# A change to a kernel

A Trainium2 kernel in Tile. Each change is traced through the code before it is run; then its result is given, and at the end why.

## The reference

~~~python
import math
import jax, jax.numpy as jnp
from jax import lax
import numpy as np
D_MODEL = 2048
BATCH = 1
SEQ = 256
DEPTH = 1
GLA_HEADS = 4
GLA_KEY_DIM = D_MODEL // 2
GLA_VAL_DIM = D_MODEL
GLA_HEAD_K = GLA_KEY_DIM // GLA_HEADS
GLA_HEAD_V = GLA_VAL_DIM // GLA_HEADS
GK_RANK = 16
GATE_LOGIT_NORMALIZER = 16.0
GLA_CHUNK = 64
DIFF_HEAD_DIM = 64
DIFF_HEADS = D_MODEL // (2 * DIFF_HEAD_DIM)
DIFF_QK_DIM = DIFF_HEADS * 2 * DIFF_HEAD_DIM
DIFF_VAL_DIM = DIFF_HEADS * 2 * DIFF_HEAD_DIM
Q_BLOCK = 128
SPLIT_SIZES = (
    GLA_KEY_DIM,
    GLA_KEY_DIM,
    GLA_VAL_DIM,
    GLA_VAL_DIM,
    GK_RANK,
    DIFF_QK_DIM,
    DIFF_QK_DIM,
    DIFF_VAL_DIM,
    DIFF_VAL_DIM,
    D_MODEL,
    D_MODEL,
)
N_IN = 4 * GLA_KEY_DIM // 2 + 2 * GLA_VAL_DIM + GK_RANK + 2 * DIFF_QK_DIM + 2 * DIFF_VAL_DIM + 2 * D_MODEL
EPS = 1e-6
kernel_name = "gla_diffattn_gated_hybrid"
def rmsnorm(x, g):
    xf = x.astype(jnp.float32)
    y = xf * lax.rsqrt(jnp.mean(xf * xf, axis=-1, keepdims=True) + EPS) * g.astype(jnp.float32)
    return y.astype(x.dtype)
def gla_chunked(q, k, v, gk):
    B, S, H, dk = q.shape
    dv = v.shape[-1]
    n = S // GLA_CHUNK
    def to_chunks(t):
        return t.reshape(B, n, GLA_CHUNK, H, t.shape[-1]).transpose(1, 0, 3, 2, 4)
    qc, kc, vc, gc = to_chunks(q * (dk ** -0.5)), to_chunks(k), to_chunks(v), to_chunks(gk)
    causal = jnp.tril(jnp.ones((GLA_CHUNK, GLA_CHUNK), dtype=bool))
    def step(state, inp):
        qi, ki, vi, gi = inp
        b = jnp.cumsum(gi, axis=-2)
        o_inter = jnp.einsum('bhtk,bhkv->bhtv', qi * jnp.exp(b), state)
        rel = b[:, :, :, None, :] - b[:, :, None, :, :]
        decay = jnp.exp(jnp.where(causal[:, :, None], rel, -jnp.inf))
        scores = jnp.einsum('bhtk,bhsk,bhtsk->bhts', qi, ki, decay)
        o = o_inter + jnp.einsum('bhts,bhsv->bhtv', scores, vi)
        b_last = b[:, :, -1:, :]
        state = jnp.exp(b_last[:, :, 0, :])[..., None] * state + jnp.einsum(
            'bhck,bhcv->bhkv', ki * jnp.exp(b_last - b), vi)
        return state, o
    state0 = jnp.zeros((B, H, dk, dv), jnp.float32)
    _, o = lax.scan(step, state0, (qc, kc, vc, gc))
    return o.transpose(1, 0, 3, 2, 4).reshape(B, S, H, dv)
def diff_attention(q, k, v, lam):
    B, S, H, _, d = q.shape
    nb = S // Q_BLOCK
    qb = (q * (d ** -0.5)).reshape(B, nb, Q_BLOCK, H, 2, d).transpose(1, 0, 2, 3, 4, 5)
    kpos = jnp.arange(S)
    def block(args):
        qi, i = args
        s = jnp.einsum('bqhmd,bkhmd->bhmqk', qi, k).astype(jnp.float32)
        qpos = i * Q_BLOCK + jnp.arange(Q_BLOCK)
        mask = kpos[None, :] <= qpos[:, None]
        p = jax.nn.softmax(jnp.where(mask, s, -jnp.inf), axis=-1)
        w = p[:, :, 0] - lam * p[:, :, 1]
        return jnp.einsum('bhqk,bkhv->bqhv', w.astype(v.dtype), v)
    o = lax.map(block, (qb, jnp.arange(nb)))
    return o.transpose(1, 0, 2, 3, 4).reshape(B, S, H, 2 * d)
def setup_inputs(seed: int = 0) -> dict:
    key = jax.random.key(seed)
    ks = jax.random.split(key, 13)
    f32 = jnp.float32
    x = jax.random.normal(ks[0], (BATCH, SEQ, D_MODEL), f32)
    pre_norm_g = 1.0 + 0.02 * jax.random.normal(ks[1], (DEPTH, D_MODEL), f32)
    post_norm_g = 1.0 + 0.02 * jax.random.normal(ks[2], (DEPTH, D_MODEL), f32)
    w_in = jax.random.normal(ks[3], (DEPTH, D_MODEL, N_IN), f32) * D_MODEL ** -0.5
    gla_gk_w2 = jax.random.normal(ks[4], (DEPTH, GK_RANK, GLA_KEY_DIM), f32) * GK_RANK ** -0.5
    gla_gk_b = 0.1 * jax.random.normal(ks[5], (DEPTH, GLA_KEY_DIM), f32)
    gla_norm_g = 1.0 + 0.02 * jax.random.normal(ks[6], (DEPTH, GLA_HEAD_V), f32)
    diff_lambda = 0.1 * jax.random.normal(ks[7], (DEPTH, 4, DIFF_HEAD_DIM), f32)
    diff_norm_g = 1.0 + 0.02 * jax.random.normal(ks[8], (DEPTH, 2 * DIFF_HEAD_DIM), f32)
    w_branch_a = jax.random.normal(ks[9], (DEPTH, GLA_VAL_DIM, D_MODEL), f32) * GLA_VAL_DIM ** -0.5
    w_branch_b = jax.random.normal(ks[10], (DEPTH, DIFF_VAL_DIM, D_MODEL), f32) * DIFF_VAL_DIM ** -0.5
    w_out = jax.random.normal(ks[11], (DEPTH, D_MODEL, D_MODEL), f32) * D_MODEL ** -0.5
    return {"x": x, "pre_norm_g": pre_norm_g, "post_norm_g": post_norm_g, "w_in": w_in,
            "gla_gk_w2": gla_gk_w2, "gla_gk_b": gla_gk_b, "gla_norm_g": gla_norm_g,
            "diff_lambda": diff_lambda, "diff_norm_g": diff_norm_g,
            "w_branch_a": w_branch_a, "w_branch_b": w_branch_b, "w_out": w_out}
def reference(x, pre_norm_g, post_norm_g, w_in, gla_gk_w2, gla_gk_b, gla_norm_g,
              diff_lambda, diff_norm_g, w_branch_a, w_branch_b, w_out):
    B, S, _ = x.shape
    offsets = list(np.cumsum(SPLIT_SIZES)[:-1])
    for l in range(DEPTH):
        h = rmsnorm(x, pre_norm_g[l])
        proj = h @ w_in[l]
        (a_q, a_k, a_v, a_g, a_lr, b_q, b_k, b_v, b_g, m_a, m_b) = jnp.split(proj, offsets, axis=-1)
        gk = jax.nn.log_sigmoid((a_lr @ gla_gk_w2[l] + gla_gk_b[l]).astype(jnp.float32)) / GATE_LOGIT_NORMALIZER
        o_a = gla_chunked(
            a_q.astype(jnp.float32).reshape(B, S, GLA_HEADS, GLA_HEAD_K),
            a_k.astype(jnp.float32).reshape(B, S, GLA_HEADS, GLA_HEAD_K),
            a_v.astype(jnp.float32).reshape(B, S, GLA_HEADS, GLA_HEAD_V),
            gk.reshape(B, S, GLA_HEADS, GLA_HEAD_K)).astype(h.dtype)
        o_a = rmsnorm(o_a, gla_norm_g[l]).reshape(B, S, GLA_VAL_DIM) * jax.nn.silu(a_g)
        y_a = o_a @ w_branch_a[l]
        lam_init = 0.8 - 0.6 * math.exp(-0.3 * l)
        lq1, lk1, lq2, lk2 = [diff_lambda[l, i].astype(jnp.float32) for i in range(4)]
        lam = jnp.exp(jnp.sum(lq1 * lk1)) - jnp.exp(jnp.sum(lq2 * lk2)) + lam_init
        o_b = diff_attention(
            b_q.reshape(B, S, DIFF_HEADS, 2, DIFF_HEAD_DIM),
            b_k.reshape(B, S, DIFF_HEADS, 2, DIFF_HEAD_DIM),
            b_v.reshape(B, S, DIFF_HEADS, 2 * DIFF_HEAD_DIM), lam)
        o_b = rmsnorm(o_b, diff_norm_g[l]) * (1.0 - lam_init)
        o_b = o_b.reshape(B, S, DIFF_VAL_DIM) * jax.nn.silu(b_g)
        y_b = o_b @ w_branch_b[l]
        merged = jax.nn.sigmoid(m_a) * y_a + jax.nn.sigmoid(m_b) * y_b
        out = merged @ w_out[l]
        x = x + rmsnorm(out, post_norm_g[l])
    return x
_drawn_inputs = setup_inputs
def setup_inputs(seed=0):
    import zlib
    import numpy as np
    out = dict(_drawn_inputs(seed))
    spreads = {}
    factors = {}
    for name, (base, spread) in spreads.items():
        noise = np.random.default_rng([zlib.crc32(name.encode()), seed]).standard_normal(out[name].shape)
        drawn = base * np.exp(spread * noise) if base else spread * noise
        out[name] = __import__('jax').numpy.asarray(drawn.astype(out[name].dtype))
    for name, factor in factors.items():
        out[name] = (out[name] * factor).astype(out[name].dtype)
    return out
~~~

## The kernel

This version passes the check below.

~~~python
from contextlib import ExitStack
import concourse.bass as bass
from concourse import mybir
from concourse._compat import with_exitstack
F32 = mybir.dt.float32
F32R = mybir.dt.float32r
BF16 = mybir.dt.bfloat16
U8 = mybir.dt.uint8
AF = mybir.ActivationFunctionType
ALU = mybir.AluOpType
AX = mybir.AxisListType
P = 128
D = 2048
S = 256
KT = D // P
EPS = 1e-6
LAM_INIT = 0.2
LEVELS = (1, 2, 4, 8, 16, 32, 64)
VG = (416, 416, 416, 416, 400)
RANK = 16
AHEAD = 4
WARM = 11
def chunk_plan():
    plan = []
    at = 0
    for g, n in enumerate(VG):
        lr = RANK if g == 0 else 0
        plan.append((f"v{g}", "tok", "w_in", ([(6144, RANK)] if lr else []) + [(2048 + at, n - lr if lr else n)]))
        at += n - lr
    for hf in range(2):
        for name, base in (("k", 1024), ("q", 0)):
            for c in range(4):
                plan.append((f"{name}{hf}{c}", "chan", "w_in", [(base + 512 * hf + P * c, P)]))
    for g in range(4):
        plan.append((f"ag{g}", "tok", "w_in", [(4096 + 512 * g, 512)]))
    o = 6144 + RANK
    def heads(g):
        plan.append((f"dv{g}", "tok", "w_in", [(o + 4096 + 512 * g, 512)]))
        plan.append((f"bg{g}", "tok", "w_in", [(o + 6144 + 512 * g, 512)]))
        for pair in range(2):
            for n, name in enumerate(("dq", "dk")):
                for c in (2 * pair, 2 * pair + 1):
                    plan.append((f"{name}{g}{c}", "chan", "w_in", [(o + 2048 * n + 512 * g + P * c, P)]))
    def gate(br, f):
        plan.append((f"m{br}{f}", "chan", "w_in", [(o + 8192 + 2048 * br + P * f, P)]))
    def branch(br, f):
        plan.append((f"y{br}{f}", "chan", ("w_branch_a", "w_branch_b")[br], [(P * f, P)]))
    heads(0)
    heads(1)
    for f in range(KT):
        gate(0, f)
        branch(0, f)
    heads(2)
    heads(3)
    for f in range(KT):
        gate(1, f)
    for f in range(KT):
        branch(1, f)
    for g in range(4):
        plan.append((f"o{g}", "tok", "w_out", [(512 * g, 512)]))
    return plan
@with_exitstack
def hybrid_kernel(ctx: ExitStack, tc, xt, xn, preg, postg, w, w2, gkb, glag, lamv, diffg, ident_d, causal_d, lmask_d, out):
    nc = tc.nc
    pe, act, dve, pool, sp = nc.tensor, nc.scalar, nc.vector, nc.gpsimd, nc.sync
    const = ctx.enter_context(tc.tile_pool(name="const", bufs=1))
    wpool = ctx.enter_context(tc.tile_pool(name="wpool", bufs=3))
    big = ctx.enter_context(tc.tile_pool(name="big", bufs=32))
    small = ctx.enter_context(tc.tile_pool(name="small", bufs=2))
    psum = ctx.enter_context(tc.tile_pool(name="psum", bufs=4, space=bass.MemoryType.PSUM))
    count = [0]
    def u(shape, name, dtype=F32):
        count[0] += 1
        return big.tile(shape, dtype, tag="u", name=f"{name}_{count[0]}")
    def sm(shape, name, dtype=F32, bufs=2):
        count[0] += 1
        return small.tile(shape, dtype, tag=name, name=f"{name}_{count[0]}", bufs=bufs)
    def t2(shape, name):
        count[0] += 1
        return small.tile(shape, F32, tag="t2", name=f"{name}_{count[0]}", bufs=8)
    def ps(tag):
        count[0] += 1
        return psum.tile([P, 512], F32, tag=tag, name=f"{tag}_{count[0]}")
    def f32(ap):
        return ap.bitcast(F32)
    plan = chunk_plan()
    halves = []
    off = 0
    for key, kind, _, cols in plan:
        n = sum(c for _, c in cols)
        size = (4 if kind == "tok" else KT) * n
        for _ in range(KT // 4 if kind == "tok" else 1):
            halves += [(key, off, size, 0), (key, off, size, 1)]
            off += size * P
    ready = {}
    emitted = [0]
    raws = {}
    def emit_half():
        j = emitted[0]
        emitted[0] += 1
        key, at, size, h = halves[j]
        if h == 0:
            raws[at] = wpool.tile([P, 2048], F32, tag="raw", name=f"raw_{at}")
        raw = raws[at]
        src = w[at : at + P * size].rearrange("(p n) -> p n", p=P)
        n = size // 2
        fine = 2 if j == 0 else 1
        if h == 0:
            if j < 8:
                load_x(j)
            for a, b in ((0, n // 2), (n // 2, n), (n, size)) if j == 0 else ((0, n), (n, size)) if j < 8 else ((0, size),):
                i = sp.dma_start(raw[:, a:b], src[:, a:b])
                if j < 8:
                    tc.keep_in_program_order(i)
            if j < 8:
                load_x(j + 1)
        if j < 8:
            prep_x(2 * j)
            if j:
                prep_x(2 * j + 1)
        if key == "o3" and j + 1 < len(halves):
            hi_t, lo_t = u([P, 1024], "keep", F32R), u([P, 1024], "keep", F32R)
        else:
            hi_t = wpool.tile([P, 1024], F32R, tag="hi", name=f"hi_{j}")
            lo_t = wpool.tile([P, 1024], F32R, tag="lo", name=f"lo_{j}")
        for i in range(fine):
            a, b = n * i // fine, n * (i + 1) // fine
            r = raw[:, n * h + a : n * h + b]
            act.activation(hi_t[:, a:b], r, AF.Copy)
            dve.tensor_tensor(out=lo_t[:, a:b], in0=r, in1=f32(hi_t[:, a:b]), op=ALU.subtract)
            if j == 0 and i == 0:
                prep_x(1)
        ready[j] = (key, hi_t, lo_t)
    used = [0]
    def take(key):
        j = used[0]
        used[0] += 1
        while emitted[0] < min(j + 1 + AHEAD, len(halves)):
            emit_half()
        name, hi, lo = ready.pop(j)
        assert name == key, (name, key)
        return hi, lo
    xh = [u([P, 4, S], "xh", F32R) for _ in range(4)]
    xl = [u([P, 4, S], "xl", F32R) for _ in range(4)]
    preg_s = const.tile([P, KT], F32, name="preg_s")
    pool.dma_start(preg_s, preg)
    act.preload_act_table_set("natural_log_exp_and_others")
    xraw = [u([P, 4, S], "xraw") for _ in range(4)]
    def load_x(i):
        tc.keep_in_program_order(sp.dma_start(xraw[i // 2][:, 2 * (i % 2) : 2 * (i % 2) + 2, :], xt[:, 2 * i : 2 * i + 2, :]))
    def prep_x(kt):
        i, j = kt // 4, kt % 4
        src = xraw[i][:, j, :]
        g = preg_s[:, kt : kt + 1]
        hi = xh[i][:, j, :]
        act.activation(hi, src, AF.Copy, scale=g)
        dve.scalar_tensor_tensor(out=xl[i][:, j, :], in0=src, scalar=g, in1=f32(hi), op0=ALU.mult, op1=ALU.subtract)
    ssum = t2([P, 512], "ssum")
    def square_x(i):
        src = xraw[i // 2][:, 2 * (i % 2) : 2 * (i % 2) + 2, :].rearrange("p a t -> p (a t)")
        t = t2([P, 512], "xsq") if i else ssum
        act.activation(t, src, AF.Square)
        if i:
            pool.tensor_tensor(out=ssum, in0=ssum, in1=t, op=ALU.add)
    ident = const.tile([P, P], F32, name="ident")
    causal = const.tile([P, 3, P], F32, name="causal")
    lmask = const.tile([P, len(LEVELS) + 2, S], U8, name="lmask")
    w2_raw = u([P, 1024], "w2_raw")
    w2_s = u([P, 1024], "w2_s", F32R)
    pool.memset(w2_raw, 0.0)
    gkb_s = const.tile([P, 8], F32, name="gkb_s")
    glag_s = const.tile([P, 4], F32, name="glag_s")
    diffg_s = const.tile([P, 1], F32, name="diffg_s")
    lam_s = sm([P, 4, 64], "lam_s", bufs=1)
    def load_constants():
        for i in range(4):
            tc.keep_in_program_order(sp.dma_start(w2_raw[32 * i : 32 * i + RANK, :], w2))
        tc.keep_in_program_order(sp.dma_start(ident, ident_d))
        for t, src in ((gkb_s, gkb), (glag_s, glag), (diffg_s, diffg), (causal, causal_d)):
            tc.keep_in_program_order(sp.dma_start(t, src))
        tc.keep_in_program_order(sp.dma_start(lam_s, lamv.partition_broadcast(P)))
        yield
        for n in range(0, len(LEVELS) + 2, 4):
            m = min(4, len(LEVELS) + 2 - n)
            t = u([P, 4, S], "lmask")
            tc.keep_in_program_order(sp.dma_start(t[:, :m, :], lmask_d[:, n : n + m, :]))
            pool.tensor_copy(lmask[:, n : n + m, :], t[:, :m, :])
            yield
    ones = const.tile([P, P], F32, name="ones")
    dve.memset(ones, 1.0)
    warm = ps("bg")
    for _ in range(WARM):
        pe.matmul(warm[:, :P], ones, ones, start=True, stop=True)
    rstd = const.tile([P, 2], F32, name="rstd")
    half_rstd = const.tile([P, 2], F32, name="half_rstd")
    rstd_bc = const.tile([P, S], F32, name="rstd_bc")
    neg_lam = const.tile([P, 1], F32, name="neg_lam")
    neg_half = const.tile([P, 8], F32, name="neg_half")
    pool.memset(neg_half, -0.5)
    def rsqrt(dst, src):
        pool.tensor_tensor(out=dst, in0=src, in1=neg_half[:, : src.free_size()], op=ALU.pow)
    def norm():
        bank = ps("bg")
        for b in range(2):
            for i in range(2):
                c = S * i + P * b
                pe.matmul(bank[:, 2 * b : 2 * b + 2], ssum[:, c : c + P], ones[:, :2], start=i == 0, stop=i == 1)
        tot = sm([P, 2], "ssq2", bufs=1)
        dve.tensor_scalar(out=tot, in0=bank[:, :4].rearrange("p (b i) -> p b i", b=2)[:, :, 0], scalar1=1.0 / D, scalar2=EPS, op0=ALU.mult, op1=ALU.add)
        rsqrt(rstd, tot)
        dve.tensor_scalar(out=half_rstd, in0=rstd, scalar1=0.5, scalar2=None, op0=ALU.mult)
    def norm_row():
        bank = ps("bg")
        for b in range(2):
            diag = sm([P, P], "diag")
            dve.tensor_scalar(out=diag, in0=ident, scalar1=rstd[:, b : b + 1], scalar2=None, op0=ALU.mult)
            pe.matmul(bank[:, P * b : P * b + P], ones, diag, start=True, stop=True)
        dve.tensor_copy(rstd_bc, bank[:, :S])
    def lam():
        prod = sm([P, 2, 64], "lamp", bufs=1)
        for i in range(2):
            dve.tensor_tensor(out=prod[:, i, :], in0=lam_s[:, 2 * i, :], in1=lam_s[:, 2 * i + 1, :], op=ALU.mult)
        dots = sm([P, 2], "lamd", bufs=1)
        dve.tensor_reduce(out=dots, in_=prod, op=ALU.add, axis=AX.X)
        act.activation(dots, dots, AF.Exp)
        dve.tensor_scalar(out=neg_lam, in0=dots[:, 1:2], scalar1=dots[:, 0:1], scalar2=-LAM_INIT, op0=ALU.subtract, op1=ALU.add)
        dve.tensor_scalar(out=diffg_s, in0=diffg_s, scalar1=1.0 - LAM_INIT, scalar2=None, op0=ALU.mult)
    def x_ops(kt):
        return xh[kt // 4][:, kt % 4, :], xl[kt // 4][:, kt % 4, :]
    tasks = []
    DONE = object()
    latest = [None]
    def pump(n=1):
        with tc.issue_after(latest[0]):
            for task in tasks[:n]:
                if next(task, DONE) is DONE:
                    tasks.remove(task)
    def product(out, pairs, first, last):
        for n, (lhs, rhs) in enumerate(pairs):
            i = pe.matmul(out, lhs, rhs, start=first and n == 0, stop=last and n == len(pairs) - 1)
        return i.ins
    def token_major(key, n, ops, step=1):
        banks = [ps("mm"), ps("mm")]
        for q in range(8):
            hi, lo = take(key)
            for j in range(2):
                kt = 2 * q + j
                wh, wl = hi[:, n * j : n * j + n], lo[:, n * j : n * j + n]
                ah, al = ops(kt)
                for b in range(2):
                    t = slice(P * b, P * b + P)
                    latest[0] = product(banks[b][:, :n], ((ah[:, t], wh), (ah[:, t], wl), (al[:, t], wh)), kt == 0, kt == KT - 1)
            if q % 2:
                pump(step)
        return banks
    def channel_major(key, ops):
        o = ps("mm")[:, :S]
        for h in range(2):
            hi, lo = take(key)
            for j in range(8):
                kt = 8 * h + j
                wh, wl = hi[:, P * j : P * j + P], lo[:, P * j : P * j + P]
                ah, al = ops(kt)
                latest[0] = product(o, ((wh, ah), (wh, al), (wl, ah)), kt == 0, kt == KT - 1)
        return o
    def gate(bank, b, dst):
        t = t2([P, 512], "tanh")
        act.activation(t, bank, AF.Tanh, scale=half_rstd[:, b : b + 1])
        dve.scalar_tensor_tensor(out=dst, in0=t, scalar=1.0, in1=bank, op0=ALU.add, op1=ALU.mult)
    def split_out(bank, hi, lo, gain):
        act.activation(hi, bank, AF.Copy, scale=gain)
        dve.scalar_tensor_tensor(out=lo, in0=bank, scalar=gain, in1=f32(hi), op0=ALU.mult, op1=ALU.subtract)
    vh = [u([P, 2, 512], "vh", F32R) for _ in range(4)]
    vl = [u([P, 2, 512], "vl", F32R) for _ in range(4)]
    lr = u([P, 2, P], "lr")
    pool.memset(lr, 0.0)
    gp = [u([P, 2, 4, P], "gp") for _ in range(2)]
    ones_r = const.tile([P, P], F32R, name="ones_r")
    act.activation(ones_r, ones, AF.Copy)
    def forget_gate():
        bank = ps("bg")
        for b in range(2):
            pe.transpose(bank[:, P * b : P * b + P], lr[:, b, :], ident)
        top = t2([P, 512], "lrh").bitcast(F32R)
        lrt = sm([P, S], "lrt", F32R, bufs=1)
        act.activation(top[:, :S], bank[:, :S], AF.Copy)
        for i in (0, 64):
            act.activation(lrt[i : i + 32, :], bank[i : i + 32, :S], AF.Copy)
            r = slice(i + 32, i + 64)
            dve.tensor_tensor(out=lrt[r, :], in0=bank[r, :S], in1=f32(top[r, :S]), op=ALU.subtract)
        top = u([P, 1024], "w2h", F32R)
        r = slice(64, P)
        act.activation(w2_s[:64, :], w2_raw[:64, :], AF.Copy)
        act.activation(top[r, :], w2_raw[r, :], AF.Copy)
        dve.tensor_tensor(out=w2_s[r, :], in0=w2_raw[r, :], in1=f32(top[r, :]), op=ALU.subtract)
        yield
        for hf in range(2):
            for c in range(2):
                bank = ps("bg")
                for i in range(2):
                    ct = 4 * hf + 2 * c + i
                    o = bank[:, S * i : S * i + S]
                    pe.matmul(o, w2_s[:, P * ct : P * ct + P], lrt, start=True, stop=True)
                for i in range(2):
                    ct = 4 * hf + 2 * c + i
                    act.activation(gp[hf][:, :, 2 * c + i, :], bank[:, S * i : S * i + S].rearrange("p (b t) -> p b t", b=2), AF.Identity, bias=gkb_s[:, ct : ct + 1])
            yield
        e = [u([P, 1024], "e") for _ in range(2)]
        z = [t.rearrange("p b c t -> p (b c t)") for t in gp]
        for hf in range(2):
            act.activation(e[hf], z[hf], AF.Abs)
            yield
            act.activation(e[hf], e[hf], AF.Exp, scale=-1.0)
            yield
        for hf in range(2):
            act.activation(e[hf], e[hf], AF.Ln, bias=1.0)
        for hf in range(2):
            yield
            dve.scalar_tensor_tensor(out=z[hf], in0=z[hf], scalar=0.0, in1=e[hf], op0=ALU.min, op1=ALU.subtract)
    def evacuate(start, banks, n, lo):
        c0 = start
        while lo < n:
            h, c = c0 // 512, c0 % 512
            m = min(n - lo, 512 - c)
            for b in range(2):
                src, r = banks[b][:, lo : lo + m], rstd[:, b : b + 1]
                hi = vh[h][:, b, c : c + m]
                act.activation(hi, src, AF.Copy, scale=r)
                dve.scalar_tensor_tensor(out=vl[h][:, b, c : c + m], in0=src, scalar=r, in1=f32(hi), op0=ALU.mult, op1=ALU.subtract)
            lo += m
            c0 += m
    def first_group(banks):
        for i in range(8):
            square_x(i)
            if i == 3:
                yield
        yield
        norm()
        for b in range(2):
            for i in range(4):
                act.activation(lr[:, b, 32 * i : 32 * i + RANK], banks[b][:, :RANK], AF.Copy, scale=rstd[:, b : b + 1])
        evacuate(0, banks, VG[0], RANK)
        yield
    start = VG[0] - RANK
    for g, n in enumerate(VG):
        banks = token_major(f"v{g}", n, x_ops)
        if g == 0:
            tasks.append(first_group(banks))
            tasks.append(load_constants())
            continue
        evacuate(start, banks, n, 0)
        start += n
        if g == 2:
            with tc.issue_after(latest[0]):
                norm_row()
            lam()
            tasks.append(forget_gate())
    att = [None, None]
    def view(t, off, *dims):
        base = t[:, 0:1] if len(t.shape) == 2 else t.rearrange("p a b c -> p (a b c)")[:, 0:1]
        return bass.AP(base.tensor, base.offset + off, [list(base.ap[0])] + [list(d) for d in dims])
    def gla_scores(hf, q, k):
        pre = gp[hf]
        suf = u([P, 2, 4, P], "suf")
        aall = u([P, 3, 2, P], "att")
        a = aall[:, :2]
        ah, al = u([P, 3, 2, P], "ath", F32R), u([P, 3, 2, P], "atl", F32R)
        att[hf] = ah, al
        flat3 = "p a h t -> p (a h t)"
        es, eh, el = aall.rearrange(flat3), ah.rearrange(flat3), al.rearrange(flat3)
        pairs = "p (g i t) -> p g i t"
        def add_pairs(dst, src, n):
            dst = dst.rearrange("p (g t) -> p g t", t=n)
            src = src.rearrange(pairs, i=2, t=n)
            pool.tensor_tensor(out=dst, in0=src[:, :, 0, :], in1=src[:, :, 1, :], op=ALU.add)
        pool.tensor_tensor(out=suf, in0=q, in1=k, op=ALU.mult)
        add_pairs(es[:, :512], suf.rearrange("p b c t -> p (b c t)"), P)
        pool.memset(suf, 0.0)
        yield
        for n, m in enumerate(LEVELS):
            segs = 256 // m
            late = ((512 - m, 2), (2 * m, segs), (1, m))
            early = ((512 + m, 2), (2 * m, segs), (1, m))
            xq = t2([P, 512], "xq")
            xqv = xq.rearrange("p (b s m) -> p b s m", b=2, m=m)
            if m > 1:
                xk = t2([P, 512], "xk")
                xkv = view(xk, 0, (m, 2), (2 * m, segs), (1, m))
            act.activation(xqv, view(pre, m, *late), AF.Exp, scale=1.0 / 16.0)
            dve.tensor_tensor(out=xqv, in0=xqv, in1=view(q, m, *late), op=ALU.mult)
            if m == 1:
                pool.tensor_tensor(out=xqv, in0=xqv, in1=view(k, 0, *early), op=ALU.mult)
                add_pairs(es[:, 512:], xq, 64)
                act.activation(eh, es, AF.Copy)
                dve.tensor_tensor(out=el, in0=es, in1=f32(eh), op=ALU.subtract)
                pool.memset(a, 0.0)
            else:
                act.activation(xkv, view(suf, 0, *early), AF.Exp, scale=1.0 / 16.0)
                dve.tensor_tensor(out=xkv, in0=xkv, in1=view(k, 0, *early), op=ALU.mult)
            dve.tensor_tensor(out=view(suf, 0, *early), in0=view(suf, 0, *early), in1=view(pre, 2 * m - 1, (513 - 2 * m, 2), (2 * m, segs), (0, m)), op=ALU.add)
            dve.tensor_tensor(out=view(pre, m, *late), in0=view(pre, m, *late), in1=view(pre, m - 1, (513, 2), (2 * m, segs), (0, m)), op=ALU.add)
            yield
            bank = ps("bg")
            if m == 1:
                yield
                full = ps("bg")
                for o, c in ((full, slice(0, 512)), (bank[:, :S], slice(512, 768))):
                    pe.matmul(o, ones_r, eh[:, c], start=True, stop=False)
                    pe.matmul(o, ones_r, el[:, c], start=False, stop=True)
                dve.copy_predicated(a.rearrange("p b h t -> p (b h t)"), lmask[:, 7:9, :].rearrange("p a t -> p (a t)"), full)
            else:
                for h in range(2):
                    o = bank[:, :S].rearrange("p (b h t) -> p b h t", b=2, h=2)[:, :, h, :]
                    for i in range(2):
                        c = 2 * h + i
                        pe.matmul(o, xk[:, P * c : P * c + P], xq.rearrange("p (b c t) -> p b c t", b=2, c=4)[:, :, c, :], start=i == 0, stop=i == 1)
            dims = ((256 - m, 2), (2 * m, P // m), (1, m))
            dve.copy_predicated(view(aall, m, *dims), lmask[:, n, :].rearrange("p (b s m) -> p b s m", b=2, m=m), bank[:, :S].rearrange("p (b s m) -> p b s m", b=2, m=m))
            yield
        xq = t2([P, 512], "xq")
        xk = t2([P, 512], "xk")
        flat = "p c t -> p (c t)"
        act.activation(xq, pre[:, 1].rearrange(flat), AF.Exp, scale=1.0 / 16.0)
        dve.tensor_tensor(out=xq, in0=xq, in1=q[:, 1].rearrange(flat), op=ALU.mult)
        act.activation(xk, suf[:, 0].rearrange(flat), AF.Exp, scale=1.0 / 16.0)
        dve.tensor_tensor(out=xk, in0=xk, in1=k[:, 0].rearrange(flat), op=ALU.mult)
        yield
        bank = ps("bg")
        for h in range(2):
            for i in range(2):
                c = slice(P * (2 * h + i), P * (2 * h + i) + P)
                pe.matmul(bank[:, P * h : P * h + P], xk[:, c], xq[:, c], start=i == 0, stop=i == 1)
        act.activation(aall[:, 2].rearrange(flat), bank[:, :S], AF.Copy)
        act.activation(ah, aall, AF.Copy)
        dve.tensor_tensor(out=al, in0=aall, in1=f32(ah), op=ALU.subtract)
        yield
    for hf in range(2):
        ts = {}
        for name in ("k", "q"):
            ts[name] = u([P, 2, 4, P], name)
            for c in range(4):
                o = channel_major(f"{name}{hf}{c}", x_ops).rearrange("p (b t) -> p b t", b=2)
                bc = rstd_bc.rearrange("p (b t) -> p b t", b=2)
                if name == "k":
                    dve.tensor_tensor(out=ts[name][:, :, c, :], in0=o, in1=bc, op=ALU.mult)
                else:
                    dve.scalar_tensor_tensor(out=ts[name][:, :, c, :], in0=o, scalar=1.0 / 16.0, in1=bc, op0=ALU.mult, op1=ALU.mult)
                pump(1)
        tasks.append(gla_scores(hf, ts["q"], ts["k"]))
    oah = [u([P, 2, 2, S], "oah", F32R) for _ in range(4)]
    oal = [u([P, 2, 2, S], "oal", F32R) for _ in range(4)]
    def gla_out(hf, gates):
        og = []
        for h in range(2):
            (ah, al), xh_, xl_ = att[hf], vh[2 * hf + h], vl[2 * hf + h]
            banks = [ps("bg"), ps("bg")]
            trio = lambda i, b: ((ah[:, i, h, :], xh_[:, b, :]), (ah[:, i, h, :], xl_[:, b, :]), (al[:, i, h, :], xh_[:, b, :]))
            product(banks[0], trio(0, 0), True, True)
            product(banks[1], trio(2, 0), True, False)
            product(banks[1], trio(1, 1), False, True)
            ssq = sm([P, 2], "gssq")
            junk = sm([P, 512], "junk", BF16, bufs=1)
            for b in range(2):
                act.activation(junk, banks[b], AF.Square, accum_out=ssq[:, b : b + 1])
            dve.tensor_scalar(out=ssq, in0=ssq, scalar1=1.0 / 512.0, scalar2=EPS, op0=ALU.mult, op1=ALU.add)
            rsqrt(ssq, ssq)
            dve.tensor_tensor(out=ssq, in0=ssq, in1=half_rstd, op=ALU.mult)
            o = gates[h]
            for b in range(2):
                dve.scalar_tensor_tensor(out=o[:, b, :], in0=banks[b], scalar=ssq[:, b : b + 1], in1=o[:, b, :], op0=ALU.mult, op1=ALU.mult)
            og.append(o)
            yield
        for j in range(4):
            bank = ps("bg")
            for h in range(2):
                for b in range(2):
                    pe.transpose(bank[:, P * (2 * h + b) : P * (2 * h + b) + P], og[h][:, b, P * j : P * j + P], ident)
            i = 2 * hf + j // 2
            hi = oah[i][:, j % 2].rearrange("p h t -> p (h t)")
            lo = oal[i][:, j % 2].rearrange("p h t -> p (h t)")
            split_out(bank, hi, lo, glag_s[:, j : j + 1])
            if j % 2:
                yield
        finished.append(hf)
    finished = []
    gates = []
    for g in range(4):
        banks = token_major(f"ag{g}", 512, x_ops, 1)
        t = u([P, 2, 512], "ua")
        for b in range(2):
            gate(banks[b], b, t[:, b, :])
        gates.append(t)
        if g % 2:
            tasks.append(gla_out(g // 2, gates[g - 1 :]))
    obh, obl = [], []
    def diff_split(tq, tk, q2, kh, kl):
        for m in range(2):
            own, other = slice(64 * m, 64 * m + 64), slice(64 - 64 * m, P - 64 * m)
            act.activation(q2[own, m], tq[own], AF.Copy)
            dve.tensor_tensor(out=q2[other, m], in0=tq[own], in1=f32(q2[own, m]), op=ALU.subtract)
            act.activation(kh[own, m], tk[own], AF.Copy)
            act.activation(kh[other, m], tk[own], AF.Copy)
            dve.tensor_tensor(out=kl[own], in0=tk[own], in1=f32(kh[own, m]), op=ALU.subtract)
        yield
    def diff_pair(g, pair, q2, kh, kl, vv, uu):
        oh, ol = obh[g], obl[g]
        cm = causal.rearrange("p a t -> p (a t)")
        cuts = ((0, P), (P, 3 * P))
        yield
        for h in (2 * pair, 2 * pair + 1):
            i2 = h % 2
            prob = [t2([P, 384], f"prob{m}") for m in range(2)]
            mx = sm([P, 4], "mx", bufs=3)
            z = sm([P, 4], "z", bufs=3)
            banks = [ps("bg"), ps("bg")]
            for b in range(2):
                lo, up = cuts[b]
                t, n = slice(P * b, P * b + P), up - lo
                for m in range(2):
                    pe.matmul(banks[m][:, lo:up], q2[:, m, i2, t], kh[:, m, i2, :n], start=True, stop=False)
                for m in range(2):
                    r = slice(64 * m, 64 * m + 64)
                    pe.matmul(banks[m][:, lo:up], q2[r, m, i2, t], kl[r, i2, :n], start=False, stop=True)
            for m in range(2):
                for b in range(2):
                    lo, up = cuts[b]
                    dve.tensor_tensor_reduce(out=prob[m][:, lo:up], in0=banks[m][:, lo:up], in1=cm[:, lo:up], scale=1.0, scalar=-3e38, op0=ALU.add, op1=ALU.max, accum_out=mx[:, 2 * m + b : 2 * m + b + 1])
            dve.tensor_scalar(out=mx, in0=mx, scalar1=-0.125, scalar2=None, op0=ALU.mult)
            for m in range(2):
                for b in range(2):
                    lo, up = cuts[b]
                    i = 2 * m + b
                    act.activation(prob[m][:, lo:up], prob[m][:, lo:up], AF.Exp, scale=0.125, bias=mx[:, i : i + 1], accum_out=z[:, i : i + 1])
            yield
            c = sm([P, 2], "c", bufs=2)
            dve.reciprocal(out=c, in_=z[:, 2:4])
            dve.scalar_tensor_tensor(out=c, in0=z[:, 0:2], scalar=neg_lam, in1=c, op0=ALU.mult, op1=ALU.mult)
            for b in range(2):
                lo, up = cuts[b]
                dve.scalar_tensor_tensor(out=prob[0][:, lo:up], in0=prob[1][:, lo:up], scalar=c[:, b : b + 1], in1=prob[0][:, lo:up], op0=ALU.mult, op1=ALU.add)
            yield
            bank = ps("bg")
            for i in range(3):
                pe.transpose(bank[:, P * i : P * i + P], prob[0][:, P * i : P * i + P], ident)
            wt = t2([P, 384], "wt")
            act.activation(wt, bank[:, :384], AF.Copy)
            yield
            if h % 2 == 0:
                og = t2([P, 2, 2, P], "ogb")
            bank = ps("bg")
            hv = slice(P * h, P * h + P)
            pe.matmul(bank[:, :P], wt[:, :P], vv[:, 0, hv], start=True, stop=True)
            pe.matmul(bank[:, P : 2 * P], wt[:, P : 2 * P], vv[:, 0, hv], start=True, stop=False)
            pe.matmul(bank[:, P : 2 * P], wt[:, 2 * P :], vv[:, 1, hv], start=False, stop=True)
            ssq = sm([P, 2], "dssq", bufs=2)
            junk = sm([P, P], "junkd", BF16, bufs=1)
            for b in range(2):
                act.activation(junk, bank[:, P * b : P * b + P], AF.Square, accum_out=ssq[:, b : b + 1])
            e = sm([P, 2], "de", bufs=2)
            dve.scalar_tensor_tensor(out=e, in0=z[:, 0:2], scalar=EPS, in1=z[:, 0:2], op0=ALU.mult, op1=ALU.mult)
            dve.scalar_tensor_tensor(out=e, in0=ssq, scalar=1.0 / 128.0, in1=e, op0=ALU.mult, op1=ALU.add)
            rsqrt(e, e)
            dve.tensor_tensor(out=e, in0=e, in1=half_rstd, op=ALU.mult)
            for b in range(2):
                dve.scalar_tensor_tensor(out=og[:, h % 2, b, :], in0=bank[:, P * b : P * b + P], scalar=e[:, b : b + 1], in1=uu[:, b, hv], op0=ALU.mult, op1=ALU.mult)
            yield
        bank = ps("bg")
        for i in range(2):
            for b in range(2):
                pe.transpose(bank[:, P * (2 * i + b) : P * (2 * i + b) + P], og[:, i, b, :], ident)
        hi = oh[:, 2 * pair : 2 * pair + 2, :].rearrange("p h t -> p (h t)")
        lo = ol[:, 2 * pair : 2 * pair + 2, :].rearrange("p h t -> p (h t)")
        split_out(bank, hi, lo, diffg_s)
        yield
    def diff_heads(g):
        banks = token_major(f"dv{g}", 512, x_ops, 1)
        vv = u([P, 2, 512], "dv")
        for b in range(2):
            act.activation(vv[:, b, :], banks[b], AF.Copy, scale=rstd[:, b : b + 1])
        banks = token_major(f"bg{g}", 512, x_ops, 1)
        uu = u([P, 2, 512], "ub")
        for b in range(2):
            gate(banks[b], b, uu[:, b, :])
        obh.append(u([P, 4, S], "obh", F32R))
        obl.append(u([P, 4, S], "obl", F32R))
        for pair in range(2):
            ts = []
            for name in ("dq", "dk"):
                t = t2([P, 2, S], name)
                for c in range(2):
                    o = channel_major(f"{name}{g}{2 * pair + c}", x_ops)
                    dve.tensor_tensor(out=t[:, c, :], in0=o, in1=rstd_bc, op=ALU.mult)
                    pump(1)
                ts.append(t)
            parts = u([P, 2, 2, S], "q2", F32R), u([P, 2, 2, S], "kh", F32R), u([P, 2, S], "kl", F32R)
            tasks.insert(0, diff_split(*ts, *parts))
            tasks.append(diff_pair(g, pair, *parts, vv, uu))
    def a_ops(kt):
        h, j = kt // 4, kt % 4
        i = 2 * (h // 2) + j // 2
        return oah[i][:, j % 2, h % 2, :], oal[i][:, j % 2, h % 2, :]
    def b_ops(kt):
        return obh[kt // 4][:, kt % 4, :], obl[kt // 4][:, kt % 4, :]
    def merge_gate(br, f, dst):
        o = channel_major(f"m{br}{f}", x_ops)
        dve.tensor_tensor(out=dst, in0=o, in1=rstd_bc, op=ALU.mult)
        act.activation(dst, dst, AF.Tanh, scale=0.5)
    diff_heads(0)
    diff_heads(1)
    while len(finished) < 2:
        pump()
    part = [u([P, 4, S], "part") for _ in range(4)]
    for f in range(KT):
        t = sm([P, S], "mgate", bufs=3)
        merge_gate(0, f, t)
        pump(1)
        o = channel_major(f"y0{f}", a_ops)
        dve.scalar_tensor_tensor(out=part[f // 4][:, f % 4, :], in0=t, scalar=1.0, in1=o, op0=ALU.add, op1=ALU.mult)
        pump(1)
    diff_heads(2)
    diff_heads(3)
    gb = [u([P, 4, S], "gateb") for _ in range(4)]
    for f in range(KT):
        merge_gate(1, f, gb[f // 4][:, f % 4, :])
        pump(2)
    while tasks:
        pump()
    mh = [u([P, 4, S], "mh", F32R) for _ in range(4)]
    ml = [u([P, 4, S], "ml", F32R) for _ in range(4)]
    for f in range(KT):
        o = channel_major(f"y1{f}", b_ops)
        i, j = f // 4, f % 4
        t = gb[i][:, j, :]
        dve.scalar_tensor_tensor(out=t, in0=t, scalar=1.0, in1=o, op0=ALU.add, op1=ALU.mult)
        dve.tensor_tensor(out=t, in0=t, in1=part[i][:, j, :], op=ALU.add)
        hi = mh[i][:, j, :]
        act.activation(hi, t, AF.Copy, scale=0.5)
        dve.scalar_tensor_tensor(out=ml[i][:, j, :], in0=t, scalar=0.5, in1=f32(hi), op0=ALU.mult, op1=ALU.subtract)
    pg = [u([P, 1024], "pg") for _ in range(2)]
    for i in range(2):
        sp.dma_start(pg[i], postg[1024 * i : 1024 * i + 1024].partition_broadcast(P))
    xres = []
    for b in range(2):
        xres.append([])
        for i in range(2):
            t = u([P, 1024], "xres")
            sp.dma_start(t, xn[P * b : P * b + P, 1024 * i : 1024 * i + 1024])
            xres[b].append(t)
    yg = [[u([P, 1024], "yg") for _ in range(2)] for _ in range(2)]
    ssq = sm([P, 2, 5], "ossq", bufs=1)
    def m_ops(kt):
        return mh[kt // 4][:, kt % 4, :], ml[kt // 4][:, kt % 4, :]
    def square(b, bank, n, i):
        junk = sm([P, 512], "junk", BF16, bufs=1)
        act.activation(junk[:, :n], bank, AF.Square, accum_out=ssq[:, b, i : i + 1])
    def gain(b, bank, lo, n):
        c = slice(lo % 1024, lo % 1024 + n)
        dve.tensor_tensor(out=yg[b][lo // 1024][:, c], in0=bank, in1=pg[lo // 1024][:, c], op=ALU.mult)
    def subtotal(b, parts):
        r = sm([P, 1], "or", bufs=2)
        dve.tensor_reduce(out=r, in_=ssq[:, b, :parts], op=ALU.add, axis=AX.X)
        dve.tensor_scalar(out=r, in0=r, scalar1=1.0 / D, scalar2=EPS, op0=ALU.mult, op1=ALU.add)
        return r
    def last_part(b, bank, lo, n, i, r):
        square(b, bank, n, i)
        dve.scalar_tensor_tensor(out=r, in0=ssq[:, b, i : i + 1], scalar=1.0 / D, in1=r, op0=ALU.mult, op1=ALU.add)
        rsqrt(r, r)
        gain(b, bank, lo, n)
        for lo, up, mixed, queue in ((0, 512, False, sp), (512, 1024, False, act), (1024, 1536, False, sp), (1536, 2048, False, act)):
            c = slice(lo % 1024, lo % 1024 + up - lo)
            t, x = yg[b][lo // 1024][:, c], xres[b][lo // 1024][:, c]
            if mixed:
                act.activation(t, t, AF.Copy, scale=r)
                pool.tensor_tensor(out=t, in0=t, in1=x, op=ALU.add)
            else:
                dve.scalar_tensor_tensor(out=t, in0=t, scalar=r, in1=x, op0=ALU.mult, op1=ALU.add)
            queue.dma_start(out[P * b : P * b + P, lo:up], t)
    for g in range(3):
        banks = token_major(f"o{g}", 512, m_ops)
        for b in range(2):
            square(b, banks[b], 512, g)
            gain(b, banks[b], 512 * g, 512)
    bank = ps("mm")
    kept = []
    for q in range(8):
        kept.append(take("o3"))
        for j in range(2):
            wh, wl = (t[:, 512 * j : 512 * j + 512] for t in kept[q])
            ah, al = (t[:, :P] for t in m_ops(2 * q + j))
            product(bank, ((ah, wh), (ah, wl), (al, wh)), q + j == 0, q == 7 and j == 1)
    last_part(0, bank, 1536, 512, 3, subtotal(0, 3))
    for c in range(2):
        bank = ps("mm")
        for kt in range(KT):
            lo = 512 * (kt % 2) + 256 * c
            wh, wl = (t[:, lo : lo + 256] for t in kept[kt // 2])
            ah, al = (t[:, P:] for t in m_ops(kt))
            product(bank[:, :256], ((ah, wh), (ah, wl), (al, wh)), kt == 0, kt == KT - 1)
        if c == 0:
            square(1, bank[:, :256], 256, 3)
            gain(1, bank[:, :256], 1536, 256)
            r = subtotal(1, 4)
        else:
            last_part(1, bank[:, :256], 1792, 256, 4, r)
def kernel(**inputs):
    import numpy as np
    import concourse.bacc as bacc
    import concourse.tile as tile
    from concourse.bass_utils import run_bass_kernel_spmd
    a = {n: np.asarray(x) for n, x in inputs.items()}
    f = np.float32
    flip = lambda t: np.concatenate([t[:P], t[P:][::-1]], axis=0)
    x = flip(a["x"][0])
    mats = {n: a[n][0] for n in ("w_in", "w_branch_a", "w_branch_b", "w_out")}
    pieces = []
    for _, kind, src, cols in chunk_plan():
        m = np.concatenate([mats[src][:, c : c + n] for c, n in cols], axis=1) if len(cols) > 1 else mats[src][:, cols[0][0] : cols[0][0] + cols[0][1]]
        n = m.shape[1]
        t = m.reshape(KT, P, n).transpose(1, 0, 2)
        for q in range(4) if kind == "tok" else (None,):
            s = t if q is None else t[:, 4 * q : 4 * q + 4]
            pieces.append(np.ascontiguousarray(s).reshape(-1))
    w = np.concatenate(pieces)
    i = np.arange(P)
    low = i[None, :] <= i[:, None]
    causal = np.stack([np.where(low, 0.0, -1e30), np.zeros((P, P)), np.where(low.T, 0.0, -1e30)], axis=1).astype(f)
    lmask = np.zeros((P, len(LEVELS) + 2, S), f)
    for n, m in enumerate(LEVELS):
        for b in range(2):
            for c, t in enumerate(t for t in range(P) if (t // m) % 2 == 1 - b):
                ok = i // m == t // m + (1 if b else -1)
                for h in range(2):
                    lmask[:, n, 128 * b + 64 * h + c] = ok
    eye = np.eye(P, dtype=f)
    for r in range(2):
        lmask[:, len(LEVELS) + r] = np.concatenate([eye, eye], axis=1)
    arrays = {
        "xt": np.ascontiguousarray(x.T.reshape(KT, P, S).transpose(1, 0, 2)),
        "xn": np.ascontiguousarray(x),
        "preg": np.ascontiguousarray(a["pre_norm_g"][0].reshape(KT, P).T),
        "postg": np.ascontiguousarray(a["post_norm_g"][0]),
        "w": w,
        "w2": np.ascontiguousarray(a["gla_gk_w2"][0]),
        "gkb": np.ascontiguousarray(a["gla_gk_b"][0].reshape(8, P).T),
        "glag": np.ascontiguousarray(a["gla_norm_g"][0].reshape(4, P).T),
        "lamv": np.ascontiguousarray(a["diff_lambda"][0]),
        "diffg": np.ascontiguousarray(a["diff_norm_g"][0].reshape(P, 1)),
        "ident": np.eye(P, dtype=f),
        "causal": causal,
        "lmask": lmask,
    }
    nc = bacc.Bacc("TRN2", target_bir_lowering=False, num_devices=1)
    args = [nc.dram_tensor(f"in_{n}_dram", v.shape, mybir.dt.from_np(v.dtype), kind="ExternalInput").ap() for n, v in arrays.items()]
    args.append(nc.dram_tensor("out_0_dram", (S, D), F32, kind="ExternalOutput").ap())
    with tile.TileContext(nc) as tc:
        hybrid_kernel(tc, *args)
    r = run_bass_kernel_spmd(nc, [{f"in_{n}_dram": v for n, v in arrays.items()}], core_ids=[0])
    return flip(r.results[0]["out_0_dram"]).reshape(1, S, D)
~~~

## The check

Each version is built for the chip and then run in the instruction-level simulator with its race detector on. The run must end, and the outputs must be finite and agree with the reference within bounds. A version can fail by a data race, a semaphore race, a deadlock, NaN or inf, wrong values, a read of memory that it has not written, or a refusal by the build. The simulator fills memory that was never written with NaN and refuses most reads of bytes that still belong to an earlier tile. Tile gives a tile its slot at its first write; tiles of one tag take their slots in the order in which the code first writes them, while other ready work may be reordered; a deadlock over slots is found when the kernel is built.

## Change 1, to the kernel above

~~~diff
--- before.py
+++ after.py
@@ -573,11 +573,11 @@
         split_out(bank, hi, lo, diffg_s)
         yield
     def diff_heads(g):
-        banks = token_major(f"dv{g}", 512, x_ops, 1)
+        banks = token_major(f"dv{g}", 512, x_ops, 2)
         vv = u([P, 2, 512], "dv")
         for b in range(2):
             act.activation(vv[:, b, :], banks[b], AF.Copy, scale=rstd[:, b : b + 1])
-        banks = token_major(f"bg{g}", 512, x_ops, 1)
+        banks = token_major(f"bg{g}", 512, x_ops, 2)
         uu = u([P, 2, 512], "ub")
         for b in range(2):
             gate(banks[b], b, uu[:, b, :])
@@ -590,7 +590,7 @@
                 for c in range(2):
                     o = channel_major(f"{name}{g}{2 * pair + c}", x_ops)
                     dve.tensor_tensor(out=t[:, c, :], in0=o, in1=rstd_bc, op=ALU.mult)
-                    pump(1)
+                    pump(2)
                 ts.append(t)
             parts = u([P, 2, 2, S], "q2", F32R), u([P, 2, 2, S], "kh", F32R), u([P, 2, S], "kl", F32R)
             tasks.insert(0, diff_split(*ts, *parts))
~~~

### Trace

1. Diff, hunk by hunk. Hunk one: `token_major(f"dv{g}", ...)` and `token_major(f"bg{g}", ...)` take `step` 2 instead of 1, so each `pump(step)` advances `tasks[:2]`. Hunk two: `pump(1)` after each dq/dk channel product becomes `pump(2)`. No tile, shape or tag changes. What moves is the order in which the generators emit code that touches tags `u`, `t2`, `bg` and the `sm` tags.

2. Which generators are pending when `diff_heads(0)` starts? `token_major` pumps at odd `q` only, so 4 pumps per call. `first_group` and `load_constants` end by v3's first pump, and `forget_gate` (9 yields, done on its 10th call) ends during the k0 channels. `gla_scores` yields once after `pool.memset(suf, 0.0)`, twice per level plus once more for m == 1 (15), then twice at the end. That is 18 yields, done on the 19th call.

3. `gla_scores(0)` gets 8 calls during hf=1, 4 in ag0 and 4 in ag1, so 16. `gla_out(0)` is appended after ag1. In ag2 it gets calls 17, 18 and 19, and the fourth pump is call 1 of `gla_scores(1)`. ag3 brings that one to call 5, and then `gla_out(1)` is appended. The list is [gla_scores(1) at 5, gla_out(0), gla_out(1)].

4. With width 2, dv0's four pumps bring `gla_scores(1)` to 9 and `gla_out(0)` to 4. Is `gla_out(0)` early? It reads `att[0]`, whose final write came in call 18 of `gla_scores(0)` during ag2. That is complete, so it is correct.

5. bg0, pump 1: `gla_scores(1)` call 10, `gla_out(0)` call 5, which ends at `finished.append(hf)`. Pump 2: `tasks[:2]` is now [gla_scores(1), gla_out(1)], so call 11 runs and then call 1 of `gla_out(1)`. Pump 3 gives call 12 and h=1 of `gla_out(1)`.

6. What does `gla_out(1)` read there? `(ah, al), xh_, xl_ = att[hf], ...`, then `product(banks[0], trio(0, 0), True, True)` and its siblings. The final contents come from `act.activation(ah, aall, AF.Copy)` and `dve.tensor_tensor(out=al, in0=aall, ...)`, in the segment of call 18. The readers are emitted at calls 11 and 12, seven and six calls too soon.

7. Are the bytes unwritten at that point? `eh` and `el` are flat views of the same `ah` and `al`. At m == 1 (call 2), `act.activation(eh, es, AF.Copy)` and the following subtraction write all 768 columns, `es` having been filled by the two `add_pairs` calls (512 + 256). So the read finds written, finite data: per-channel q·k sums for the diagonal and first sub-diagonal, not score matrices. Tile orders the later write behind these reads as a WAR dependency, so no race arises; the emitted order itself carries the wrong dataflow.

8. Does a later step redo the product? `gla_out(1)` runs each head once; its remaining calls transpose `og` and write `oah[2:4]` and `oal[2:4]`, which the `y0` products consume through `a_ops`. Two of four GLA heads therefore carry values unrelated to their scores. RMS normalisation keeps them at ordinary magnitude, so the output stays finite and clearly off.

9. Could a slot deadlock at build come before that? Tag `u`, 32 slots: at the start of dv0 the live set is xh/xl 8, vh/vl 8, gates 4, seven tiles of `gla_scores(1)` and two of `att[0]`, so 29. `gla_out(0)` releases six while adding four and then releases two gates: 25, and vv makes 26. By the first q2/kh/kl trio: 8 + 7 + 8 for oah/oal + vv and uu = 25, plus 3 = 28. Below 32.

10. Tag `t2`, 8 slots: two interleaved `diff_pair` tasks hold at most prob0, prob1 and ogb each, 6. In heads(1), pair 0 is at call 10 and pair 1 at 6 when the first tq is written, and pair 0 ends on the next pump. tq and tk fit. `z` and `mx` have 3 buffers for two tasks. The `bg` banks are written and drained inside single segments. No cycle shows up.

11. `diff_split` stays ahead of its pair: inserted at index 0, it emits all its writes on the first pump, and the pair's first call only sets names. `while len(finished) < 2` is already satisfied.

12. Weighing: the early read in step 6 is fixed by program order on every schedule, and no build or race fault precedes it. The forecast is finite, wrong outputs.

Verdict before the run: it gives wrong values (chance of passing: 3 in 100).

### Result

The version gave wrong values.

~~~text
output 0 (1, 256, 2048): relative error 5.539e-01 (under 2e-2 is asked for); farthest at (0, 165, 2): -2.8454837799072266 for 1.3103936910629272
~~~

## Trying a fix

Step 6 found this: the relative error 5.539e-01 at (0, 165, 2) fits `gla_out(1)` reading `att[1]` before call 18. A repair must hold the reader at width 2, so `att[hf]` is published only after the final `ah` and `al` writes, and `gla_out` yields until then.

~~~diff
--- before.py
+++ after.py
@@ -366,5 +366,4 @@
         a = aall[:, :2]
         ah, al = u([P, 3, 2, P], "ath", F32R), u([P, 3, 2, P], "atl", F32R)
-        att[hf] = ah, al
         flat3 = "p a h t -> p (a h t)"
         es, eh, el = aall.rearrange(flat3), ah.rearrange(flat3), al.rearrange(flat3)
@@ -434,4 +433,5 @@
         act.activation(ah, aall, AF.Copy)
         dve.tensor_tensor(out=al, in0=aall, in1=f32(ah), op=ALU.subtract)
+        att[hf] = ah, al
         yield
     for hf in range(2):
@@ -451,4 +451,6 @@
     oal = [u([P, 2, 2, S], "oal", F32R) for _ in range(4)]
     def gla_out(hf, gates):
+        while att[hf] is None:
+            yield
         og = []
         for h in range(2):
~~~

`gla_scores(1)` stays ahead of `gla_out(1)` in `tasks`, so it reaches call 18 in the second pair of `diff_heads(0)`; only then can the reader start. Keeping its tiles longer gives 27 live `u` tiles before the first q2/kh/kl trio, and 26 with it, because q, k, `pre` and `suf` are finished by then. Tag `t2` stays within 8 and `bg` banks stay inside segments. A miscount is the remaining risk. Chance of passing: 91 in 100.

The patched version passed the check.

The run confirms values within bounds; the patched version was not run on a chip. Publishing `att[hf]` late, together with the wait, cures the fault while all three width-2 arguments stay. It gives up the overlap of `gla_out(1)` with `gla_scores(1)`: over seven pumps the second place only yields. `diff_pair` has no such wait on `diff_split`; list order, with `diff_split` emitting all its writes in its first call, keeps its reads later.

## Why change 1 failed

Tile orders accesses as the code emits them, so a reader emitted before the writer's final write is held to the earlier contents. With `pump(1)`, `tasks[:1]` advanced only the head, and `gla_scores(1)` had to exhaust itself before `gla_out(1)` could start. That serial order protected these lines before the change. A chip would run the same wrong dataflow and give wrong values too (not run).

The trace in hindsight. The forecast was right, and by the real cause. Steps 3, 5 and 6 decided it, and their call counts hold when recounted: 18 yields in `gla_scores`, 4 in `gla_out`. The sum of 29 at the start of `dv0` and the calls 10 and 6 at the first `tq` also hold. Step 9's 28 at the first q2/kh/kl trio is four too many: call 17 of `gla_scores(1)` comes on the last pump before that trio and is the last to read q, k, `pre` and `suf`, so only `aall`, `ah` and `al` are left of its seven tiles and the sum is 24. Its conclusion, below 32, stands. The failing run reached a numeric comparison, which settles step 9's doubt about a slot deadlock at build and step 7's about a race or unwritten read in that run. The patched version passed with the reader held back, which bears out the cause.

To carry over. When a change lets several emission generators advance in one pump, find each pair where one reads what another writes and count calls to see whether the reader can be emitted before the writer's final write. Intermediate contents in a reused tile make such an early read finite and silent.
